# A change to a kernel

A Trainium2 kernel in raw Bass. Each change is traced through the code before it is run; then its result is given, and at the end why.

## The inputs

From the reference program:

~~~python
D_MODEL = 1024
BATCH = 1
SEQ = 1024
DEPTH = 1
DEC_BATCH = 8
DEC_SEQ = 8
PAST_LEN = 1024
PAGE_SIZE = 128
HEAD_DIM = 64
MIX_WIDTH = D_MODEL
N_HEADS = MIX_WIDTH // HEAD_DIM
H_A = N_HEADS // 2
R_A = 4
G_A = H_A // R_A
H_B = N_HEADS - H_A
ROT_DIM = HEAD_DIM // 4
ROPE_THETA = 500000.0
CMP_STRIDE = 16
CMP_LEN = 2 * CMP_STRIDE
CMP_HID = 2 * HEAD_DIM
SLC_BLK = 64
SLC_TOP = 16
N_LOCAL = 2
FORCE_BONUS = 1.0e4
WIN_A = 512
DIL_PAIRS = ((128, 1), (512, 4), (2048, 16))
DIL_MAX = 2048
Q_BLK = 128
WIN_PAD = -(-WIN_A // Q_BLK) * Q_BLK
CONV_W = 3
D_FF = ((8 * D_MODEL // 3 + 255) // 256) * 256
EPS = 1e-6
TINY = 1e-30
SCALE = HEAD_DIM ** -0.5
SPLITS = (H_A * HEAD_DIM, 2 * G_A * HEAD_DIM, 2 * G_A * HEAD_DIM, 2 * G_A * HEAD_DIM, 3 * H_A, H_B * HEAD_DIM, 2 * H_B * HEAD_DIM)
IN_DIM = sum(SPLITS)
kernel_name = 'hybrid_nsa_dilated_convglu_step'
~~~

The reference program's inputs, by name, type and shape:

~~~text
x_prompt: float32 [1, 1024, 1024]
x_sample: float32 [8, 8, 1024]
cache_cmp: float32 [80, 128, 2, 2, 64]
cache_slc: float32 [80, 128, 2, 2, 64]
state_win: float32 [8, 512, 2, 2, 64]
state_dil: float32 [8, 1024, 2, 8, 64]
state_conv: float32 [8, 2, 2816]
page_table: int32 [8, 8]
g_attn: float32 [1024]
w_in: float32 [1024, 2840]
gq_a: float32 [64]
gk_cmp: float32 [64]
gk_slc: float32 [64]
gk_win: float32 [64]
gq_b: float32 [64]
gk_b: float32 [64]
pe_cmp_k: float32 [32, 64]
w1_cmp_k: float32 [2048, 128]
w2_cmp_k: float32 [128, 64]
pe_cmp_v: float32 [32, 64]
w1_cmp_v: float32 [2048, 128]
w2_cmp_v: float32 [128, 64]
w_o: float32 [1024, 1024]
g_ffn: float32 [1024]
w_gate: float32 [1024, 2816]
w_up: float32 [1024, 2816]
conv_w: float32 [3, 2816]
conv_b: float32 [2816]
w_down: float32 [2816, 1024]
~~~

## The kernel

This version passes the check below. Parts that the changes do not touch are left out, as marked.

~~~python
from contextlib import ExitStack
import numpy as np
import concourse.bass as bass
from concourse import mybir
F32 = mybir.dt.float32
F32R = mybir.dt.float32r
I32 = mybir.dt.int32
U32 = mybir.dt.uint32
ALU = mybir.AluOpType
ACT = mybir.ActivationFunctionType
AX = mybir.AxisListType.X
P = 128
D = 1024
SEQ = 1024
DB = 8
DT = 8
PAST = 1024
NS = DB * DT
E = 64
HA = 8
HB = 8
GA = 2
RA = HA // GA
# ... lines 24 to 28 left out
PAGES = PAST // PAGE
WIN = 512
# ... lines 31 to 34 left out
KC = D // P
# ... lines 36 to 40 left out
class Chain:
    def __init__(self, eng, sem):
        self.eng, self.sem, self.n, self.i, self.per = eng, sem, 0, None, 0
# ... lines 44 to 49 left out
    def enter(self, i, per, first=0):
        self.n -= first * per
# ... lines 52 to 57 left out
GROUPS = [
# ... lines 59 to 66 left out
STEPS = TILES + 1
TAIL = TILES // 2 - 1
PIECES = 4 * DB
def copy_past(eng, t, o, n, past_out):
    i, rows = n // 4, slice(n % 4 * (PAST // 4), (n % 4 + 1) * (PAST // 4))
    flat = lambda x: x.rearrange("s c h e -> (s c h e)").rearrange("(p n) -> p n", p=P)
    eng.dma_start(flat(o["dil_sample"][i, rows]), flat(t["state_dil"][i, rows])).then_inc(past_out, 16)
def copy_window(eng, t, o, scratch, past_out):
    rows = WIN - DT
    src = t["state_win"][:, DT:WIN].rearrange("b s c g e -> b (s c g e)").rearrange("b (p n) -> b p n", p=rows // 8)
    dst = o["win_sample"][:, 0:rows].rearrange("b s c g e -> b (s c g e)").rearrange("b (p n) -> b p n", p=rows // 8)
    eng.dma_start(dst, src).then_inc(past_out, 16)
    eng.dma_start(o["win_sample"][:, rows:WIN].rearrange("b s c g e -> b s (c g e)"),
                  scratch["kvw"][SEQ:TOK, :].rearrange("(b s) n -> b s n", b=DB)).then_inc(past_out, 16)
def project(nc, t, o, scratch, const, pages):
    with ExitStack() as ctx:
        sb = lambda name, shape, dt=F32: ctx.enter_context(nc.sbuf_tensor(name, shape, dt))
        ps = lambda name, shape: ctx.enter_context(nc.psum_tensor(name, shape, F32))
        sem = lambda name: ctx.enter_context(nc.semaphore(name))
        ident = const.ident
        x_at = lambda n: (pages.second[:], pages.third)[n % 4 // 2].rearrange("p (a n) -> p a n", a=2)[:, n % 2, :]
# ... lines 88 to 94 left out
        epst = sb("p_eps", [P, 1])
        raw = pages.first[:].rearrange("p (c n) -> p c n", c=KC)
        w_hi = [sb(f"p_whi{k}", [P, KC, 512], F32R) for k in range(2)]
# ... lines 98 to 106 stand in the diff
        ra = sb("p_ra", [P, 8 * ROT])
        rb = sb("p_rb", [P, 8 * ROT])
        pt = [ps(f"p_pt{k}", [P, D]) for k in range(2)]
# ... lines 110 to 135 left out
        def rows(i):
            return NS if isinstance(i, int) and i == SAMPLE else P
        def tokens(i, k):
            if isinstance(i, int):
                return slice((2 * i + k) * P, (2 * i + k) * P + rows(i))
            return bass.ds(i * (2 * P) + k * P, P)
# ... lines 142 to 163 left out
        block = ctx.enter_context(nc.Block())
        @block.sync
        def _(sp):
# ... lines 167 to 174 left out
            def load_next(G):
                sp.wait_ge(w_lo_done, KC + 4 * G)
                c1, w1 = GROUPS[G + 1][1:3]
                sp.dma_start(raw[:, :, 0:w1], t["w_in"][:, c1:c1 + w1].rearrange("(c p) n -> p c n", p=P)).then_inc(raw_in, 16)
# ... lines 179 to 181 left out
            c1 = GROUPS[0][1]
# ... lines 183 to 188 left out
            for G, (name, c0, wd, heads, _) in enumerate(GROUPS):
                if 0 < G < NG - 1:
                    load_next(G)
                def store_tile(i, k, G=G, name=name, heads=heads):
# ... lines 193 to 201 left out
                    if name in ("qa", "qb"):
                        sp.dma_start(scratch[name][tokens(i, k), :], src).then_inc(z_out[slot], 16)
                    elif name == "win_gate":
                        sp.dma_start(scratch["kvw"][tokens(i, k), :], src[:, 0:256]).then_inc(z_out[slot], 16)
                        sp.dma_start(scratch["gl"][tokens(i, k), :], src[:, 256:280]).then_inc(z_out[slot], 16)
# ... lines 207 to 232 left out
        def _(pool):
            nc.gpsimd.memset(epst[:], EPS).then_inc(eps_set, 1)
            nc.gpsimd.dma_start(pages.lane[:], t["lane"]).then_inc(pages.table_in, 16)
            nc.gpsimd.dma_start(pages.table[:], t["page_rows"]).then_inc(pages.table_in, 16)
            for c in range(0, KC, 2):
                pool.wait_ge(w_hi_done, c + 1)
                nc.gpsimd.tensor_tensor(w_lo[0][:, c, :], raw[:, c, :], w_hi[0][:, c, :].bitcast(F32), ALU.subtract).then_inc(w_lo_done, 1)
# ... lines 240 to 242 left out
            pool.wait_ge(pages.index_done, 1)
# ... lines 244 to 251 left out
        def _(act):
            act.sem_inc(z_copied, 2)
            act.wait_ge(eps_set, 1)
            def norm(n):
# ... lines 256 to 261 left out
                nc.scalar.activation(xsq[0:r, :], x_at(n)[0:r, :], ACT.Square, accum_out=xss[0:r, s]).then_inc(x_square, 1)
                act.wait_ge(x_square, n + 1)
                nc.scalar.activation(xrt[0:r, s], xss[0:r, s], ACT.Sqrt, bias=epst[0:r, :], scale=1.0 / D).then_inc(x_root, 1)
            def split_w(c0, c1):
                for c in range(c0, c1):
                    nc.scalar.activation(w_hi[0][:, c, :], raw[:, c, :], ACT.Copy).then_inc(w_hi_done, 1)
            def split_x(slot, i, k):
                r = rows(i)
                nc.scalar.activation(x_hi[:, slot, :, 0:r], xnT[:, :, tokens(i, k)], ACT.Copy).then_inc(x_hi_done, 1)
# ... lines 271 to 282 left out
            for G, (name, c0, wd, heads, _) in enumerate(GROUPS):
                def tile(i, k, G=G, heads=heads, wd=wd):
# ... lines 285 to 290 left out
                    nc.scalar.activation(z[0:r, slot, 0:wd], pz[slot][0:r, 0:wd], ACT.Copy).then_inc(z_copied, 1)
# ... lines 292 to 307 left out
                    if G + 1 < NG and k == 1:
# ... lines 309 to 311 left out
                        nc.scalar.activation(w_hi[(G + 1) % 2][:, cs, 0:w], raw[:, cs, 0:w], ACT.Copy).then_inc(w_hi_done, 1)
# ... lines 313 to 367 left out
        def _(dve):
# ... lines 369 to 375 left out
            def split_w(c):
                dve.wait_ge(w_hi_done, c + 1)
                nc.vector.tensor_tensor(w_lo[0][:, c, :], raw[:, c, :], w_hi[0][:, c, :].bitcast(F32), ALU.subtract).then_inc(w_lo_done, 1)
# ... lines 379 to 383 left out
            def split_x(slot, i, k, n):
                r = rows(i)
                dve.wait_ge(x_hi_done, n)
                nc.vector.tensor_tensor(x_lo[:, slot, :, 0:r], xnT[:, :, tokens(i, k)], x_hi[:, slot, :, 0:r].bitcast(F32),
                                        ALU.subtract).then_inc(x_lo_done, 1)
# ... lines 389 to 403 left out
            for G, (name, c0, wd, heads, grow) in enumerate(GROUPS):
                if G == 1:
# ... lines 406 to 408 left out
                    dve.wait_ge(pages.table_in, 32)
                    nc.vector.tensor_scalar(pages.index[:], pages.table[:], float(LANES), pages.lane[:, 0:1], ALU.mult, ALU.add).then_inc(pages.index_done, 1)
                def tile(i, k, G=G, heads=heads, wd=wd, grow=grow):
# ... lines 412 to 428 left out
                    if heads is not None:
# ... lines 430 to 432 left out
                        nc.vector.reduce_sum(zs3, zsq[0:r, slot, 0:a * h * E].rearrange("p (h e) -> p h e", e=E), AX).then_inc(z_reduced, 1)
                    if G + 1 < NG and k == 1:
# ... lines 435 to 437 left out
                        nc.vector.tensor_tensor(w_lo[(G + 1) % 2][:, cs, 0:w], raw[:, cs, 0:w], w_hi[(G + 1) % 2][:, cs, 0:w].bitcast(F32),
                                                ALU.subtract).then_inc(w_lo_done, 1)
# ... lines 440 to 503 left out
def tables():
# ... lines 505 to 527 left out
    rows = np.arange(P)[:, None]
    ci = rows * CMP_STRIDE
    sj = np.arange(NBLK)[None, :] * SLC_BLK
    overlap = ((ci < sj + SLC_BLK) & (ci + CMP_LEN > sj) & (rows < NCMP))
    col = np.arange(NS)[None, :]
    same = (rows // (RA * DT) == col // (RA * DT)) & (rows % DT == col % DT)
# ... lines 534 to 537 left out
def shared_constants(nc, t, ctx):
    sb = lambda name, shape: ctx.enter_context(nc.sbuf_tensor(name, shape, F32))
# ... lines 540 to 545 left out
def compress_constants(nc, t, ctx, k):
    sb = lambda name, shape: ctx.enter_context(nc.sbuf_tensor(name, shape, F32, side="right"))
# ... lines 548 to 558 left out
class Pages:
    def __init__(self, nc, ctx, held):
        sb = lambda name, shape, dt: ctx.enter_context(nc.sbuf_tensor(name, shape, dt, side="right"))
# ... lines 562 to 567 stand in the diff
        self.table_in, self.index_done, rows_in0, rows_in1 = (ctx.enter_context(nc.semaphore("k_" + x))
                                                              for x in ("table_in", "index_done", "rows_in0", "rows_in1"))
        self.rows_in = [rows_in0, rows_in1]
    def rows(self, m, i):
        if m % 2 == 0:
            return self.first[:, i * PAGES * 2 * P:(i + 1) * PAGES * 2 * P]
        return (self.second[:], self.third)[i]
    def gather(self, nc, t, m, i):
# ... lines 576 to 585 stand in the diff
    sb = lambda name, shape, dt=F32: ctx.enter_context(nc.sbuf_tensor(name, shape, dt))
    sem = lambda name: ctx.enter_context(nc.semaphore(name))
    b = Bag()
# ... lines 589 to 599 left out
    b.kv_nat = held.kv
    b.kvc_nat = sb("a_kvc_nat", [P, GA, 2, E])
    b.kd_k = sb("a_kd_k", [P, KD, 512])
    b.pages = sb("a_pages", [1, DB * PAGES], I32)
# ... lines 604 to 608 left out
class Loader:
    def __init__(self, sp, t, o, scratch, b):
        self.sp, self.t, self.b = sp, t, b
        self.dil = o["dil_prompt"].rearrange("b s c h e -> (b s) (c h e)").rearrange("(a p) n -> p a n", p=P)
        self.slc = o["slc_prompt"].rearrange("b s c g e -> (b s) (c g e)").rearrange("(a p) n -> p a n", p=P)
        self.win = scratch["kvw"][0:SEQ, :].rearrange("(a p) n -> p a n", p=P)
        self.qb, self.qa = (scratch[x][0:SEQ, :].rearrange("(a p) n -> p a n", p=P) for x in ("qb", "qa"))
# ... lines 616 to 626 left out
    def kd(self, i, c):
        dst, done = ((self.b.kd_k, self.b.kdk_in), (self.b.kd_v, self.b.kdv_in))[c]
        rows = self.t["state_dil"][i, :, c, :, :].rearrange("s h e -> s (h e)")
        far = rows[0:PAST // 2, :].rearrange("(k g r) n -> k g r n", k=2, r=16)
        for k in range(2):
            self.sp.dma_start(dst[:, k, :], far[k, :, 0:8, :]).then_inc(done, 16)
        self.sp.dma_start(dst[:, 2:KD, :], rows[PAST // 2:PAST, :].rearrange("(p j) n -> p j n", j=4)).then_inc(done, 16)
    def page(self, i, n):
        return self.sp.value_load(self.b.pages[0:1, i * PAGES + n:i * PAGES + n + 1], min_val=0, max_val=self.t["cache_slc"].shape[0] - 1)
def prepare(nc, t, o, scratch, const, b, pages):
    ident, w1, w2, peT = const.ident, const.w1, const.w2, const.peT
    JOBS = DB // 2
    PROMPT = 1
    TURNS = 3
    with ExitStack() as ctx:
        sb = lambda name, shape, dt=F32: ctx.enter_context(nc.sbuf_tensor(name, shape, dt))
        sem = lambda name: ctx.enter_context(nc.semaphore(name))
        q_new = sb("c_q_new", [P, 2, 512])
        k_new = sb("c_k_new", [NS, 512 + 2 * P])
        rows = [[pages.rows(k, i).rearrange("p (j c n) -> p j c n", j=PAGES, c=2) for i in range(2)] for k in range(2)]
# ... lines 647 to 659 left out
        rows_in = pages.rows_in
# ... lines 661 to 674 left out
        def _(sp):
            ld = Loader(sp, t, o, scratch, b)
            sp.dma_start(q_new[0:NS, 0, :], scratch["qb"][SEQ:TOK, :]).then_inc(new_in, 16)
            for g in range(GA):
                sp.dma_start(q_new[0:NS, 1, :].rearrange("p (r g e) -> p r g e", g=GA, e=E)[:, :, g, :],
                             scratch["qa"][SEQ:TOK, g * RA * E:(g + 1) * RA * E].rearrange("p (r e) -> p r e", e=E)).then_inc(new_in, 16)
# ... lines 681 to 690 left out
            sp.dma_start(b.gate_p[:], scratch["gl"][0:SEQ, :].rearrange("(a p) c -> p a c", p=P)).then_inc(gates_in, 16)
            for n in range(DB):
                sp.dma_start(b.gate_s[:, n, :], scratch["gl"][SEQ + n * DT:SEQ + (n + 1) * DT, :].rearrange("s (h c) -> h s c", c=3)).then_inc(gates_in, 16)
# ... lines 694 to 702 left out
            sp.dma_start(scratch["kvc"], kv).then_inc(kv_out, 16)
            sp.dma_start(b.pages[:], t["page_table"].rearrange("(o b) n -> o (b n)", o=1)).then_inc(b.pages_in, 16)
# ... lines 705 to 717 left out
        def _(pe):
# ... lines 719 to 722 left out
            def turn(m):
                pe.wait_ge(rows_in[m % 2], 32 * (m // 2 + 1))
# ... lines 725 to 732 left out
            def hid(m):
                final = chunk(m, len(chunks_of(m)) - 1)
                for k in range(TURNS):
                    pe.wait_ge(t_evac[(final - k) % TURNS], (final - k) // TURNS + 1)
# ... lines 737 to 745 left out
            def project_kv(m):
# ... lines 747 to 756 left out
                if m == PROMPT:
                    final = chunk(JOBS - 1, len(chunks_of(JOBS - 1)) - 1)
                    for k in range(TURNS):
                        pe.wait_ge(t_evac[(final - k) % TURNS], (final - k) // TURNS + 1)
# ... lines 761 to 904 left out
PASSES = HB + HA
# ... lines 906 to 911 left out
def base(p):
    return p * ND if p < HB else HB * ND + (p - HB) * NN
# ... lines 914 to 1023 left out
def score_banks():
# ... lines 1025 to 1030 left out
    used, at, prior = [-1, -1, -1], {}, {}
    for u in range(NU):
        n = -(-width(u) // 512)
        first = min(range(3 - n + 1), key=lambda x: (max(used[x:x + n]), x))
# ... lines 1035 to 1052 left out
def attend(nc, t, o, scratch, const, b, past_out, held):
# ... lines 1054 to 1059 left out
    with ExitStack() as ctx:
        sb = lambda name, shape, dt=F32: ctx.enter_context(nc.sbuf_tensor(name, shape, dt))
        sem = lambda name: ctx.enter_context(nc.semaphore(name))
# ... lines 1063 to 1109 left out
        acc_out = [sem(f"l_acc_out{k}") for k in range(2)]
        win_out, oT_out = sem("l_win_out"), sem("l_oT_out")
        block = ctx.enter_context(nc.Block())
        waited = {}
        def need(eng, event, value):
            if waited.get((id(eng), id(event)), 0) < value:
                waited[id(eng), id(event)] = value
                eng.wait_ge(event, value)
# ... lines 1118 to 1146 left out
        def _(sp):
            ld = Loader(sp, t, o, scratch, b)
            sp.dma_start(o["win_prompt"].rearrange("b s c g e -> (b s) (c g e)"), scratch["kvw"][SEQ - WIN:SEQ, :]).then_inc(win_out, 16)
# ... lines 1150 to 1162 left out
            def store(p):
                row = 512 + p * E if p < HB else (p - HB) % RA * P + (p - HB) // RA * E
                sp.wait_ge(o_free, TOTAL[p, 2] + 1)
                sp.dma_start(scratch["oTp"][row:row + E, :], acc[p % 2 * E:(p % 2 + 1) * E, :]).then_inc(acc_out[p % 2], 16)
            for s in stages():
                p, at = pass_at(s)
                for j, cols in ((4, slice(0, SEQ // 2)), (2, slice(SEQ // 2, SEQ))):
                    if s == UNIT["d", HB - 1, j] + 1:
                        done(sp, masked, s - 1)
                        sp.dma_start(masks[:, cols], t["masks"][:, M_SLC + cols.start:M_SLC + cols.stop]).then_inc(mask_in, 16)
                for kind, n in split_at[s - 1] if s >= 0 else ():
                    if kind == "Q" and n + 2 < PASSES:
# ... lines 1175 to 1180 left out
                for e in turn_at[s]:
# ... lines 1182 to 1187 left out
                    if e[0] == "ksw" and e[2] == 2 and e[1] + 1 < PASSES:
# ... lines 1189 to 1191 left out
                if u is not None and sample(u):
# ... lines 1193 to 1196 left out
                    if kind == "sl" and q + 1 < PASSES:
                        filled(sp, "pv", u)
                        load_v(q + 1 - HB)
                    if kind == "sw" and q + 1 < PASSES:
                        filled(sp, "pv", u)
                        load_wv(q + 1 - HB)
                if s == base(PASSES - 1) + 2:
                    need(sp, v_kept, 12)
                    for c in range(2):
                        for dst, src in w_o_rows(t, c):
                            sp.dma_start(held.w(c)[dst, :], src).then_inc(held.w_in[c], 16)
                if s == base(HB):
                    load_v(0)
# ... lines 1210 to 1215 stand in the diff
            store(PASSES - 1)
            emptied(sp, ("pv", UNIT["sw", PASSES - 1, 0]))
            sp.dma_start(scratch["oT"], oT_s[:]).then_inc(oT_out, 16)
            for k in range(2):
                sp.wait_ge(acc_out[k], 16 * (PASSES // 2))
# ... lines 1221 to 1223 left out
        def _(pool):
# ... lines 1225 to 1227 left out
            def split(kind, n):
                if kind == "Q":
                    need(pool, q_hi, n + 1)
                    nc.gpsimd.tensor_tensor(q_split[:, :, E:2 * E], b.q_nat[:, n % 2], q_split[:, :, 0:E].bitcast(F32), ALU.subtract).then_inc(q_lo, 1)
                elif kind == "K":
                    need(pool, k_hi, n + 1)
                    nc.gpsimd.tensor_tensor(k_split[:, :, E:2 * E], b.kv_nat[:, n % 2, :, 0, :], k_split[:, :, 0:E].bitcast(F32), ALU.subtract).then_inc(k_lo, 1)
                elif kind == "V":
                    if BEFORE[n] is not None:
                        need(pool, pv_done, last_job(BEFORE[n]) + 1)
                    if n == 11:
                        filled(pool, "pv", UNIT["sd", HB - 1, 0])
                    need(pool, b.kv_in[n % 2], 32 * (n // 2 + 1))
                    nc.gpsimd.tensor_copy(v_held[slot_of(n)], b.kv_nat[:, n % 2, :, 1, :]).then_inc(v_kept, 1)
                else:
                    need(pool, c_hi, n + 1)
                    nc.gpsimd.tensor_tensor(c_split[:, n, E:2 * E], b.kvc_nat[0:NS, n, 0, :], c_split[:, n, 0:E].bitcast(F32), ALU.subtract)
                    nc.gpsimd.tensor_tensor(vc_split[:, n, E:2 * E], b.kvc_nat[:, n, 1, :], vc_split[:, n, 0:E].bitcast(F32), ALU.subtract).then_inc(c_lo, 1)
            def norm(u):
# ... lines 1247 to 1253 left out
                if sample(u):
# ... lines 1255 to 1258 left out
                    elif kind == "sc":
# ... lines 1260 to 1269 left out
            for s in stages():
# ... lines 1271 to 1275 left out
                if u is not None and UNITS[u][0] == "c":
                    done(pool, masked, u)
                    e = e_ring[:, u % E_SLOTS, 0:TILES * NS].rearrange("p (a n) -> p a n", n=NS)
                    nc.gpsimd.tensor_tensor(e, e, c_min[:].unsqueeze(2).to_broadcast([P, TILES, NS]), ALU.subtract).then_inc(c_shifted, 1)
# ... lines 1280 to 1293 left out
        def _(pe):
# ... lines 1295 to 1376 left out
            def pv(u):
                kind, p, j = UNITS[u]
                i = sample_of(p)
                if kind in "dlw":
# ... lines 1381 to 1388 left out
                    first = kind != "w"
# ... lines 1390 to 1639 left out
        def _(dve):
# ... lines 1641 to 1698 left out
            def take_low(u):
                for n in range(prompt_chunks(u)):
                    need(dve, hi_done, PART[u, n] + 1)
                    nc.vector.tensor_tensor(pc[NS:P, n * 512:(n + 1) * 512], t_ps[CH["tr", u, n] % RING][0:NS, :],
                                            pc[0:NS, n * 512:(n + 1) * 512].bitcast(F32), ALU.subtract).then_inc(taken["v"], 1)
# ... lines 1704 to 1754 left out
            for s in stages():
# ... lines 1756 to 1762 left out
                if u is not None:
                    if sample(u):
                        take_sample(u)
                    elif UNITS[u][0] == "c":
# ... lines 1767 to 1769 left out
                for e in turn_at[s]:
                    if e[0] in ("ot", "sel1", "sel2"):
                        choose(e)
                    elif not by_act(e):
# ... lines 1774 to 1778 left out
                if u is not None and UNITS[u][0] in "dw" and UNITS[u][2] % 2 == 0:
                    kind, p, j = UNITS[u]
                    n = TOTAL[p, j]
                    need(dve, o_copied, n + 1)
                    if j == 6 and p >= 2:
                        need(dve, acc_out[p % 2], 16 * (p // 2))
# ... lines 1785 to 1788 left out
HALF = D // 2
PARTS = [(0, 384), (384, 384), (768, 320)]
KEPT = (CONV_W - 1) * (1 + DB)
GATE, UP = 1, 0
STATE_ROWS = [P, P, (CONV_W - 1) * DB * CHUNKS - 2 * P]
def finish(nc, t, o, scratch, past_out, held):
    with ExitStack() as ctx:
        sem = lambda name: ctx.enter_context(nc.semaphore(name))
        ps = lambda name, shape: ctx.enter_context(nc.psum_tensor(name, shape, F32))
        sb = lambda name, shape, dt=F32: ctx.enter_context(nc.sbuf_tensor(name, shape, dt))
        ident = sb("f_ident", [P, P])
        x = sb("f_x", [P, STEPS, D])
        h_hi = sb("f_h_hi", [P, KC, TOK], F32R)
        h_lo = sb("f_h_lo", [P, KC, TOK], F32R)
        past = sb("m_past", [P, CHUNKS, (CONV_W - 1) * DB])
# ... lines 1804 to 1810 stand in the diff
            w_lo = sb("o_w_lo", [P, KC, D], F32R)
            gain = sb("o_gain", [P, D])
            ss = sb("o_ss", [P, 2])
# ... lines 1814 to 1819 stand in the diff
        sb = lambda name, shape, dt=F32: ctx.enter_context(nc.sbuf_tensor(name, shape, dt))
        raw_gu = sb("m_raw_gu", [P, 2, KC, P])[:]
        rows_a = raw_gu.rearrange("p m c n -> p (m c n)")
        gu_hi = [sb("m_gu_hi0", [P, 2, KC, P], F32R)]
        gu_lo = [sb("m_gu_lo0", [P, 2, KC, P], F32R)]
        gu_hi.append(sb("m_gu_hi1", [P, 2, KC, P], F32R))
# ... lines 1826 to 1832 stand in the diff
        kept = sb("m_kept", [P, CHUNKS, KEPT])
        ext_s = sb("m_ext_s", [P, DB, CONV_W - 1 + DT])
        ext = sb("m_ext", [P, CONV_W - 1 + SEQ])
        g_lo = sb("m_g_lo", [P, 2, SEQ], F32R)
        g_s = sb("m_g_s", [P, 2, NS])
        ph = ps("o_ph", [P, D])
        py = [ps(f"o_py{k}", [P, D]) for k in range(3)]
        bank = lambda pair, n: pair[:, n * 512:(n + 1) * 512]
        pa, pu = [bank(py[k], 0) for k in range(2)], [bank(py[k], 1) for k in range(2)]
        pd = [bank(ph, 0), bank(ph, 1), bank(py[2], 0)]
# ... lines 1843 to 1849 stand in the diff
        squared, rooted, h_ready = sem("o_squared"), sem("o_rooted"), sem("o_h_ready")
        h_turned, h_hi_done, h_lo_done = sem("o_h_turned"), sem("o_h_hi_done"), sem("o_h_lo_done")
        (taps_in, state_in, state_turned, past_done, wd_in, gu_hi_done, gu_lo_done, wd_hi_done, wd_lo_done, filled, copied,
# ... lines 1853 to 1859 left out
        block = ctx.enter_context(nc.Block())
        def tile_rows(n):
            return NS if n == TILES else P
        def tokens(n):
            return slice(n * P, n * P + tile_rows(n))
        chunks = lambda ap: ap.rearrange("p (c q) -> p c q", c=KC)
        o_cols = scratch["oTp"].rearrange("(c p) n -> p c n", p=P)
        def load_rows(eng, n):
            src = o_cols[:, :, tokens(n)] if n < TILES else scratch["oT"]
            eng.dma_start(rows[:, n % 2, :, 0:tile_rows(n)], src).then_inc(rows_in[n % 2], 16)
# ... lines 1870 to 1877 left out
            return slice(2 * i + k, 2 * i + k + 1)
        def loop_pairs(eng, body):
            for i in range(PAIRS):
# ... lines 1881 to 1888 stand in the diff
            sp.dma_start(ident[:], t["ident"]).then_inc(const_in, 16)
            sp.dma_start(gain[:], t["g_ffn"]).then_inc(const_in, 16)
            flat = t["state_conv"].rearrange("b w (c p) -> (b w c) p", p=P)
# ... lines 1892 to 1895 left out
            for n in range(STEPS):
                if n >= 2:
                    sp.wait_ge(x_in[n % 2], 16 * (n // 2))
                if n < TILES:
                    sp.wait_ge(w_lo_done, n + 1)
                    sp.dma_start(x[:, n, :], t["x_prompt"][0, n * P:(n + 1) * P, :]).then_inc(x_in[n % 2], 16)
# ... lines 1902 to 1914 stand in the diff
                rows = slice(at, at + 2 * P)
                sp.dma_start(raw_d, t["w_down"][rows, :].rearrange("(k p) n -> p k n", p=P)).then_inc(wd_in, 16)
            load_gu(0, 0)
            sp.wait_ge(y_added, STEPS)
            sp.dma_start(x[NS:P, TILES, 0:HALF], x[0:NS, TILES, HALF:D]).then_inc(x_moved, 16)
            sp.wait_ge(y_filled, STEPS)
            load_wd(0)
            def body(i, more):
# ... lines 1923 to 1929 left out
                if i == 9:
                    copy_window(sp, t, o, scratch, past_out)
# ... lines 1932 to 1947 left out
            for src, cols in (rows_a, slice(0, 2 * D)), (raw_d.rearrange("p k n -> p (k n)")[:, 0:DFF - 2 * D], slice(2 * D, DFF)):
                sp.dma_start(o["conv_prompt"].rearrange("b w f -> (b w) f")[:, cols], src[0:CONV_W - 1]).then_inc(y_out, 16)
                sp.dma_start(o["conv_sample"].rearrange("b w f -> (b w) f")[:, cols], src[CONV_W - 1:KEPT]).then_inc(y_out, 16)
# ... lines 1951 to 1953 left out
        def _(pool):
            nc.gpsimd.memset(epst[:], EPS).then_inc(eps_set, 1)
            pool.wait_ge(y_filled, STEPS)
            nc.gpsimd.memset(ext[:, 0:CONV_W - 1], 0.0).then_inc(zeroed, 1)
        @block.tensor
        def _(pe):
            o_products = ((o_hi, w_hi), (o_hi, w_lo), (o_lo, w_hi))
            def product(n, c, half, j, first, final):
# ... lines 1962 to 1968 stand in the diff
                if n > 0:
                    pe.wait_ge(h_lo_done, n)
# ... lines 1971 to 1980 stand in the diff
                    if c == KC - 1:
                        last.then_inc(y_filled, 1)
            pe.wait_ge(const_in, 32)
            pe.wait_ge(state_in, 16 * len(STATE_ROWS))
            for j, r in enumerate(STATE_ROWS):
# ... lines 1986 to 1992 stand in the diff
                    for j in range(3):
                        for c in range(KC):
                            last = product(n, c, half, j, j == 0 and c == 0, j == 2 and c == KC - 1)
                last.then_inc(y_filled, 1)
# ... lines 1997 to 2001 left out
            def part(i, q):
# ... lines 2003 to 2005 left out
                elif q == 0:
# ... lines 2007 to 2009 left out
                for m, bank in (GATE, pa), (UP, pu):
                    if q % 3 == 0:
                        pe.wait_ge(gu_lo_done, i * 4 + 2 * k + {GATE: 1, UP: 2}[m])
                    for j, (ws, hs) in enumerate(products):
                        for c in range(KC):
                            last = nc.tensor.matmul(bank[q % 2][:, 0:w], ws[k][:, m, c, :], hs[:, c, t0:t0 + w], start=(j == 0 and c == 0), stop=(j == 2 and c == KC - 1))
                last.then_inc(filled, 1)
            def down(i, units):
                for d in units:
# ... lines 2019 to 2026 left out
                    if tile == TILES:
                        for k in range(2):
                            for x in range(2):
                                last = nc.tensor.matmul(down_bank(i, d)[x * NS:(x + 1) * NS, :], g_s[:, k, :], raw_d[:, k, x * HALF:(x + 1) * HALF],
# ... lines 2031 to 2038 left out
            def body(i, first, last):
                for q in range(NP):
                    part(i, q)
                    if first and q == 0:
                        turn_h(STEPS - 1)
                    if not first and q in DOWN_AFTER:
# ... lines 2045 to 2055 left out
                last.then_inc(kept_turned, 1)
        @block.scalar
        def _(act):
# ... lines 2059 to 2067 stand in the diff
                act.wait_ge(h_turned, n + 1)
                nc.scalar.activation(h_hi[:, :, tokens(n)], chunks(ph[:])[:, :, 0:r], ACT.Copy).then_inc(h_hi_done, 1)
            def square(n):
# ... lines 2071 to 2076 left out
                nc.scalar.activation(root[0:r, k], ss[0:r, k], ACT.Sqrt, bias=epst[0:r, :], scale=1.0 / D).then_inc(rooted, 1)
            def split_gu(i, k, m):
                act.wait_ge(gu_in[m], 16 * (2 * i + k + 1))
                if i == 0 and k == 0:
# ... lines 2081 to 2089 stand in the diff
            act.wait_ge(state_turned, 1)
            square(0)
            split_o(3)
            square(1)
            for n in range(2, STEPS):
                split_h(n - 2)
                if n == STEPS - 1:
                    split_gu(0, 0, GATE)
                square(n)
                if n + 2 < STEPS:
                    split_o(n + 2)
            split_gu(0, 0, UP)
            split_h(STEPS - 2)
            split_h(STEPS - 1)
            def split_g(i, q):
                k, t0, w = q // 3, PARTS[q % 3][0], prompt_width(q)
                act.wait_ge(g_made, i * NP + (q + 1))
                nc.scalar.activation(g_hi[:, k, t0:t0 + w], gated[q % 2][:, 0:w], ACT.Copy).then_inc(g_hi_done, 1)
            act.wait_ge(zeroed, 1)
            act.wait_ge(past_done, 1)
            def body(i, first, last):
                for q in range(NP):
# ... lines 2112 to 2114 left out
                    if first and q == 0:
# ... lines 2116 to 2118 left out
                    ins = nc.scalar.activation(ext[:, CONV_W - 1 + t0:CONV_W - 1 + t0 + wp], a[:, 0:wp], ACT.Copy)
                    if wp < w:
                        a_s = a[:, wp:w].rearrange("p (b s) -> p b s", s=DT)
                        nc.scalar.activation(ext_s[:, :, 0:CONV_W - 1], past[:, chunk_in(i, k), :].rearrange("p a (b w) -> p (a b) w", w=CONV_W - 1), ACT.Copy)
                        ins = nc.scalar.activation(ext_s[:, :, CONV_W - 1:], a_s, ACT.Copy)
                    ins.then_inc(copied, 1)
                    if wp < w:
                        nc.scalar.activation(kept[:, chunk_in(i, k), 0:CONV_W - 1], a[:, wp - CONV_W + 1:wp].unsqueeze(1), ACT.Copy)
                        nc.scalar.activation(kept[:, chunk_in(i, k), CONV_W - 1:KEPT].rearrange("p a (b w) -> p (a b) w", w=CONV_W - 1),
                                             a_s[:, :, DT - CONV_W + 1:], ACT.Copy)
                    act.wait_ge(convolved, i * NP + (q + 1))
                    nc.scalar.activation(c, c, ACT.Silu).then_inc(silu_done, 1)
                    if q == 0:
                        if not first:
                            split_g(i - 1, NP - 1)
                        split_gu(i, 1, GATE)
                        split_gu(i, 1, UP)
                    else:
                        if not first and q <= 3:
# ... lines 2138 to 2140 left out
                    if q == 3 and not last:
                        split_gu(i + 1, 0, GATE)
                        split_gu(i + 1, 0, UP)
                    if q == (3 if last else 4):
                        act.wait_ge(wd_in, i * 16 + 16)
                        nc.scalar.activation(wd_hi[:], raw_d, ACT.Copy).then_inc(wd_hi_done, 1)
                    if last and q == 3:
                        split_g(i, 3)
            loop_pairs(act, body)
            split_g(PAIRS - 1, NP - 1)
        @block.vector
# ... lines 2152 to 2158 stand in the diff
                dve.wait_ge(h_hi_done, n + 1)
                nc.vector.tensor_tensor(h_lo[:, :, tok], chunks(ph[:])[:, :, 0:r], h_hi[:, :, tok].bitcast(F32), ALU.subtract).then_inc(h_lo_done, 1)
            def add_x(n):
                r, k = tile_rows(n), slice(n % 2, n % 2 + 1)
                dve.wait_ge(x_in[n % 2], 16 * (n // 2 + 1))
                dve.wait_ge(y_filled, n + 1)
                nc.vector.tensor_tensor(x[0:r, n, :], py[n % 3][0:r, :], x[0:r, n, :], ALU.add).then_inc(y_added, 1)
# ... lines 2166 to 2168 left out
                nc.vector.scalar_tensor_tensor(out=hn[0:r, n % 2, :], in0=x[0:r, n, :], scalar=rroot[0:r, k], in1=gain[0:r, :],
                                               op0=ALU.mult, op1=ALU.mult).then_inc(h_ready, 1)
            def split_gu(i, k, m):
# ... lines 2172 to 2180 stand in the diff
            dve.wait_ge(state_turned, 1)
            nc.vector.tensor_copy(past[:], ph[:, 0:CHUNKS * 16].rearrange("p (n c) -> p c n", c=CHUNKS)).then_inc(past_done, 1)
            dve.wait_ge(const_in, 32)
            add_x(0)
            split_o(3)
            add_x(1)
            for n in range(2, STEPS):
                split_h(n - 2)
                if n == STEPS - 1:
                    split_gu(0, 0, GATE)
                add_x(n)
                if n + 2 < STEPS:
                    split_o(n + 2)
            split_gu(0, 0, UP)
# ... lines 2195 to 2197 left out
            def split_g(i, q):
                k, t0, w = q // 3, PARTS[q % 3][0], prompt_width(q)
                dve.wait_ge(g_hi_done, i * NP + (q + 1))
                nc.vector.tensor_tensor(g_lo[:, k, t0:t0 + w], gated[q % 2][:, 0:w], g_hi[:, k, t0:t0 + w].bitcast(F32), ALU.subtract).then_inc(g_lo_done, 1)
# ... lines 2202 to 2209 left out
            def body(i, first, last):
                for q in range(NP):
# ... lines 2212 to 2223 left out
                    if not first:
# ... lines 2225 to 2230 left out
                    if not first and q == 0:
                        split_g(i - 1, NP - 1)
                    if not first:
# ... lines 2234 to 2236 left out
                    if q == 0:
                        split_gu(i, 1, GATE)
# ... lines 2239 to 2242 left out
                    if q == (3 if last else 4):
                        dve.wait_ge(wd_hi_done, i + 1)
                        nc.vector.tensor_tensor(wd_lo[:], raw_d, wd_hi[:].bitcast(F32), ALU.subtract).then_inc(wd_lo_done, 1)
# ... lines 2246 to 2276 left out
SCRATCH = {"qa": (TOK, HA * E), "qb": (TOK, HB * E), "kvw": (TOK, 2 * GA * E), "gl": (TOK, 3 * HA), "kvc": (NS, 2, GA, E),
           "oTp": (D, SEQ), "oT": (P, KC, NS)}
def build(nc, t, o):
    scratch = {n: nc.dram_tensor("scratch_" + n, s, F32, kind="Internal").ap() for n, s in SCRATCH.items()}
    with ExitStack() as outer:
        past_out = outer.enter_context(nc.semaphore("past_out"))
        held = Held(nc, outer)
        with ExitStack() as ctx:
            const = shared_constants(nc, t, ctx)
            with ExitStack() as early:
                compress_constants(nc, t, early, const)
                pages = Pages(nc, early, held)
# ... lines 2289 to 2317 left out
~~~

## The check

Each version is built for the chip and then run in the instruction-level simulator with its race detector on. The run must end, and the outputs must be finite and agree with the reference within bounds. A version can fail by a data race, a semaphore race, a deadlock, NaN or inf, wrong values, a read of memory that it has not written, or a refusal by the build. The simulator fills memory that was never written with NaN and refuses most reads of bytes that still belong to an earlier tile.

## Change 1, to the kernel above

~~~diff
--- before.py
+++ after.py
@@ -98,9 +98,8 @@
         w_lo = [sb(f"p_wlo{k}", [P, KC, 512], F32R) for k in range(2)]
         x_hi = sb("p_xhi", [P, 2, KC, P], F32R)
         x_lo = sb("p_xlo", [P, 2, KC, P], F32R)
-        z = sb("p_z", [P, 2, 512])
-        zsq = sb("p_zsq", [P, 2, 512])
-        xsq = zsq[:].rearrange("p a n -> p (a n)")
+        xsq = pages.sums[:, 1].rearrange("p c q -> p (c q)")
+        z, zsq = (pages.sums[:, k].rearrange("p c q -> p (c q)").rearrange("p (a n) -> p a n", a=2) for k in range(2))
         zss = sb("p_zss", [P, 2, 8])
         zrt = sb("p_zrt", [P, 2, 8])
         zrr = sb("p_zrr", [P, 2, 8])
@@ -562,6 +561,7 @@
         self.first = sb("k_first", [P, 2 * PAGES * 2 * P], F32)
         self.second = sb("k_second", [P, PAGES * 2 * P], F32)
         self.third = held.kv[:].rearrange("p s a x n -> p (s a x n)")
+        self.sums = held.sums
         self.table = sb("k_table", [P, DB], I32)
         self.index = sb("k_index", [P, DB], U32)
         self.lane = sb("k_lane", [P, 1], F32)
@@ -576,10 +576,13 @@
         src = t["cache_cmp"].rearrange("b (l p) c g e -> (b l) (p c g e)", l=LANES)
         n = 2 * m + i
         nc.gpsimd.indirect_dma_start(self.rows(m, i), None, src, bass.IndirectOffsetOnAxis(self.index[:, n:n + 1], 0)).then_inc(self.rows_in[m % 2], 16)
+LATE = RA - 1
 class Held:
     def __init__(self, nc, ctx):
         self.kv = ctx.enter_context(nc.sbuf_tensor("a_kv_nat", [P, 2, TILES, 2, E], F32, side="right"))
+        self.sums = ctx.enter_context(nc.sbuf_tensor("o_rows", [P, 2, KC, P], F32, side="right"))
         self.w_in = [ctx.enter_context(nc.semaphore(f"o_w_in{c}")) for c in range(KC)]
+        self.rows_in = [ctx.enter_context(nc.semaphore(f"o_rows_in{k}")) for k in range(2)]
     def w(self, c):
         return self.kv[:, c].rearrange("p a x n -> p (a x n)")
 def attention_buffers(nc, ctx, held):
@@ -1210,6 +1213,13 @@
                     load_wv(0)
                 if p > 0 and at == LAG_V + 1:
                     store(p - 1)
+                if s == base(PASSES - 1) + 10:
+                    for k in range(2):
+                        need(sp, acc_out[k], 16 * (PASSES // 2 - k))
+                    cols = scratch["oTp"].rearrange("(c p) n -> p c n", p=P)
+                    for n in range(2):
+                        for at_c, c0, c1 in ((0, 0, LATE), (LATE, LATE + 1, KC)):
+                            sp.dma_start(held.sums[:, n, at_c:at_c + c1 - c0, :], cols[:, c0:c1, n * P:(n + 1) * P]).then_inc(held.rows_in[n], 16)
                 if s < NU and p >= HB and at in (7, 17):
                     done(sp, masked, s)
                     copy_past(sp, t, o, 2 * (p - HB) + (at == 17), past_out)
@@ -1804,7 +1814,6 @@
         taps = sb("m_taps", [P, CHUNKS, 4])
         with ExitStack() as half:
             sb = lambda name, shape, dt=F32: half.enter_context(nc.sbuf_tensor(name, shape, dt))
-            rows = sb("o_rows", [P, 2, KC, P])
             o_hi = sb("o_o_hi", [P, 2, KC, P], F32R)
             o_lo = sb("o_o_lo", [P, 2, KC, P], F32R)
             w_hi = sb("o_w_hi", [P, KC, D], F32R)
@@ -1814,6 +1823,7 @@
             root = sb("o_root", [P, 2])
             rroot = sb("o_rroot", [P, 2])
             epst = sb("o_eps", [P, 1])
+        rows = held.sums
         w_raw = [held.w(c) if c < 2 else x[:, c, :] for c in range(KC)]
         hn = held.kv[:].rearrange("p s a x n -> p s (a x n)")
         state = hn[:, 0, 0:len(STATE_ROWS) * P].rearrange("p (j n) -> p j n", n=P)
@@ -1826,7 +1836,7 @@
         gu_lo.append(sb("m_gu_lo1", [P, 2, KC, P], F32R))
         wd_hi = sb("m_wd_hi", [P, 2, D], F32R)
         wd_lo = sb("m_wd_lo", [P, 2, D], F32R)
-        raw_d = sb("m_raw_d", [P, 2, D])[:]
+        raw_d = rows[:].rearrange("p k c q -> p k (c q)")
         conv = [sb("m_conv", [P, 512])[:], hn[:, 1, 0:512]]
         gated = [sb("m_gated", [P, 512])[:], hn[:, 1, 512:D]]
         g_hi = sb("m_g_hi", [P, 2, SEQ], F32R)
@@ -1843,7 +1853,7 @@
         const_in, eps_set, o_chain = sem("o_const_in"), sem("o_eps_set"), sem("o_vchain")
         x_in = [sem(f"o_x_in{k}") for k in range(2)]
         w_in = held.w_in
-        rows_in = [sem(f"o_rows_in{k}") for k in range(2)]
+        rows_in, late_in = held.rows_in, sem("o_late_in")
         w_hi_done, w_lo_done = sem("o_w_hi_done"), sem("o_w_lo_done")
         o_hi_done, o_lo_done = sem("o_o_hi_done"), sem("o_o_lo_done")
         y_filled, y_added = sem("o_y_filled"), sem("o_y_added")
@@ -1881,8 +1891,8 @@
                 body(i, i == 0, i == PAIRS - 1)
         @block.sync
         def _(sp):
-            load_rows(sp, 0)
-            load_rows(sp, 1)
+            for n in range(2):
+                sp.dma_start(rows[:, n, KC - 1, :], o_cols[:, LATE, tokens(n)]).then_inc(late_in, 16)
             for c in range(2, KC):
                 for dst, src in w_o_rows(t, c):
                     sp.dma_start(x[dst, c, :], src).then_inc(w_in[c], 16)
@@ -1902,13 +1912,13 @@
                 else:
                     sp.dma_start(x[0:NS, n, :], t["x_sample"].rearrange("b s d -> (b s) d")).then_inc(x_in[n % 2], 16)
                 if n + 2 < STEPS:
-                    sp.wait_ge(o_lo_done, n + 1)
+                    sp.wait_ge(o_lo_done, max(3, n + 2))
                     load_rows(sp, n + 2)
             def load_gu(i, k):
                 cols = slice((2 * i + k) * P, (2 * i + k + 1) * P)
                 for m, name in (GATE, "w_gate"), (UP, "w_up"):
                     if i == 0 and k == 0:
-                        sp.wait_ge(o_lo_done, {GATE: STEPS - 1, UP: STEPS}[m])
+                        sp.wait_ge(o_lo_done, {GATE: STEPS, UP: STEPS + 1}[m])
                     sp.dma_start(raw_gu[:, m], t[name][:, cols].rearrange("(c p) n -> p c n", p=P)).then_inc(gu_in[m], 16)
             def load_wd(i):
                 at = i * 2 * P
@@ -1962,7 +1972,8 @@
                 r = tile_rows(n)
                 a, w = o_products[j]
                 hs = slice(half * HALF, (half + 1) * HALF)
-                return nc.tensor.matmul(py[n % 3][0:r, hs], a[:, n % 2, c, 0:r], w[:, c, hs], start=first, stop=final)
+                x = c if n >= 2 or c < LATE else KC - 1 if c == LATE else c - 1
+                return nc.tensor.matmul(py[n % 3][0:r, hs], a[:, n % 2, x, 0:r], w[:, c, hs], start=first, stop=final)
             def turn_h(n):
                 r = tile_rows(n)
                 pe.wait_ge(h_ready, n + 1)
@@ -1971,10 +1982,13 @@
                 for c in range(KC):
                     last = nc.tensor.transpose(ph[:, c * P:c * P + r], hn[0:r, n % 2, c * P:(c + 1) * P], ident[0:r, 0:r])
                 last.then_inc(h_turned, 1)
-            pe.wait_ge(o_lo_done, 2)
             for c in range(KC):
                 pe.wait_ge(w_lo_done, c + 1)
                 for n in range(2):
+                    if c == 0:
+                        pe.wait_ge(o_lo_done, n + 1)
+                    elif c == LATE and n == 0:
+                        pe.wait_ge(o_lo_done, 3)
                     for half in range(2):
                         for j in range(3):
                             last = product(n, c, half, j, c == 0 and j == 0, c == KC - 1 and j == 2)
@@ -1986,7 +2000,7 @@
                 last = nc.tensor.transpose(ph[:, j * P:j * P + r], state[0:r, j, :], ident[0:r, 0:r])
             last.then_inc(state_turned, 1)
             for n in range(2, STEPS):
-                pe.wait_ge(o_lo_done, n + 1)
+                pe.wait_ge(o_lo_done, n + 2)
                 if n >= 3:
                     pe.wait_ge(y_added, n - 2)
                 for half in range(2):
@@ -2059,9 +2073,8 @@
             act.wait_ge(eps_set, 1)
             def split_o(n):
                 r = tile_rows(n)
-                act.wait_ge(rows_in[n % 2], 16 * (n // 2 + 1))
-                if n >= 2:
-                    act.wait_ge(y_filled, n - 1)
+                act.wait_ge(rows_in[n % 2], 16 * (n // 2 + 2))
+                act.wait_ge(y_filled, n - 1)
                 nc.scalar.activation(o_hi[:, n % 2, :, 0:r], rows[:, n % 2, :, 0:r], ACT.Copy).then_inc(o_hi_done, 1)
             def split_h(n):
                 r = tile_rows(n)
@@ -2081,9 +2094,12 @@
                     act.wait_ge(y_filled, {GATE: STEPS - 1, UP: STEPS}[m])
                 nc.scalar.activation(gu_hi[k][:, m], raw_gu[:, m], ACT.Copy).then_inc(gu_hi_done, 1)
             for c in range(KC):
-                if c == 2:
-                    split_o(0)
-                    split_o(1)
+                if c < 2:
+                    act.wait_ge(rows_in[c], 32)
+                    nc.scalar.activation(o_hi[:, c, 0:KC - 1, :], rows[:, c, 0:KC - 1, :], ACT.Copy).then_inc(o_hi_done, 1)
+                if c == LATE:
+                    act.wait_ge(late_in, 32)
+                    nc.scalar.activation(o_hi[:, :, KC - 1, :], rows[:, :, KC - 1, :], ACT.Copy).then_inc(o_hi_done, 1)
                 act.wait_ge(w_in[c], 16 * len(w_o_rows(t, c)))
                 nc.scalar.activation(w_hi[:, c, :], w_raw[c], ACT.Copy).then_inc(w_hi_done, 1)
             split_o(2)
@@ -2152,7 +2168,7 @@
         def _(dve):
             def split_o(n):
                 r = tile_rows(n)
-                dve.wait_ge(o_hi_done, n + 1)
+                dve.wait_ge(o_hi_done, n + 2)
                 nc.vector.tensor_tensor(o_lo[:, n % 2, :, 0:r], rows[:, n % 2, :, 0:r], o_hi[:, n % 2, :, 0:r].bitcast(F32), ALU.subtract).then_inc(o_lo_done, 1)
             def split_h(n):
                 r, tok = tile_rows(n), tokens(n)
@@ -2172,9 +2188,12 @@
                 dve.wait_ge(gu_hi_done, i * 4 + 2 * k + {GATE: 1, UP: 2}[m])
                 nc.vector.tensor_tensor(gu_lo[k][:, m], raw_gu[:, m], gu_hi[k][:, m].bitcast(F32), ALU.subtract).then_inc(gu_lo_done, 1)
             for c in range(KC):
-                if c == 2:
-                    split_o(0)
-                    split_o(1)
+                if c < 2:
+                    dve.wait_ge(o_hi_done, c + 1)
+                    nc.vector.tensor_tensor(o_lo[:, c, 0:KC - 1, :], rows[:, c, 0:KC - 1, :], o_hi[:, c, 0:KC - 1, :].bitcast(F32), ALU.subtract).then_inc(o_lo_done, 1)
+                if c == LATE:
+                    dve.wait_ge(o_hi_done, 3)
+                    nc.vector.tensor_tensor(o_lo[:, :, KC - 1, :], rows[:, :, KC - 1, :], o_hi[:, :, KC - 1, :].bitcast(F32), ALU.subtract).then_inc(o_lo_done, 1)
                 dve.wait_ge(w_hi_done, c + 1)
                 nc.vector.tensor_tensor(w_lo[:, c, :], w_raw[c], w_hi[:, c, :].bitcast(F32), ALU.subtract).then_inc(w_lo_done, 1)
             split_o(2)
~~~

### Trace

1. Hunks in order.
   - `project`: `z`, `zsq`, `xsq` become views of `pages.sums`.
   - `Pages`: gains `self.sums`.
   - `Held`: adds `o_rows` [P,2,KC,P] (8192 bytes per partition, right side), `rows_in`, and `LATE = 3`.
   - `attend` sync: at `base(15)+10`, waits on `acc_out` and makes two loads per slot into `held.sums`.
   - `finish`: `rows` leaves the `half` stack, `raw_d` becomes a view of it, and `late_in` is new.
   - `finish` sync: late loads and new `o_lo_done` thresholds for `load_rows` and `load_gu`.
   - PE: slot index `x` and new waits.
   - ACT and DVE: head splits of seven chunks, then a late split, with shifted counts.

2. Project views. `sums[:, 0]` and `sums[:, 1]` hold 1024 floats each, reshaped to [P,2,512]. Old `xsq` was all of `zsq`, and new `xsq` is all of `sums[:, 1]`, so the aliasing matches. Writers and readers keep their names. Closed.

3. Could the early load in `attend` read rows of `oTp` not yet stored? `store(p)` uses `row = ... (p - HB) % RA * P + (p - HB) // RA * E`. Pass 15 gives 3*128+64 = 448, which is chunk 3; pass 14 gives 2*128+64 = 320, chunk 2. The loads take chunks 0..2 into positions 0..2 and 4..7 into positions 3..6, omitting chunk 3. The waits are `16 * (8 - k)`: `acc_out[0]` at 128 covers even passes 0..14, and `acc_out[1]` at 112 covers odd passes 1..13. Each is the full count of its stores, so data has landed. Closed, provided `store(14)` at `at == LAG_V + 1` precedes stage +10 on the same queue; `LAG_V` is in omitted lines.

4. Does chunk 3 arrive before use? The first sync instructions in `finish` load chunk `LATE` of tiles 0 and 1 into position 7, raising `late_in` to 32. `attend` sync ends on `acc_out[k]` at 128 for both k. ACT waits `late_in` 32 and splits position 7 at c=3. PE maps c=0,1,2 to itself, c=3 to 7, c=4..7 to 3..6. That agrees with the load layout.

5. Counts. `rows_in[0]`: 32 from `attend`, then 48 at n=2, 64 at n=4, 96 at n=8; the wait `16 * (n // 2 + 2)` gives 48, 64, 96. `rows_in[1]`: 48 at n=3, 80 at n=7. `o_hi_done` and `o_lo_done`: 1, 2, late 3, then `split_o(n)` is n+2, so n=2 is 4, n=7 is 9, n=8 is 10. DVE waits n+2 and PE waits n+2. Reload: n=0 and n=1 wait 3, n=2 waits 4 (`split_o(2)`), n=6 waits 8 (`split_o(6)`). Slots are released by the right split.

6. Deadlock at the head? Sync issues late loads and all `w_in` loads for c=2..7 before its first `o_lo_done` wait. ACT at c=3 needs only `late_in` and `w_in[3]`; DVE follows; PE at c=0 needs 1 and 2, and at c=3 needs 3. None of these waits depends on a later PE action. Closed.

7. `raw_d` on `rows`: `load_wd(0)` follows `y_filled` at STEPS=9. Tile 8's matmuls waited `o_lo_done` 10, so the last reader of `rows` is done. Closed.

8. What else did removing `rows` from `half` move? `half` allocates in order and its bytes are reused from `raw_gu` onward. Before, by offset in KiB: `rows` 0-8, `o_hi` 8-16, `o_lo` 16-24, `w_hi` 24-56. The reusing tensors were `raw_gu` 0-8, `gu_hi[0]` 8-16, `gu_lo[0]` 16-24. So `raw_gu` lay exactly on `rows`, and `load_gu(0, 0)` correctly waited only for `o_lo_done`, the last reader of `rows`. Now `half` starts with `o_hi` 0-8, then `o_lo` 8-16 and `w_hi` 16-48, while `raw_gu` is still 0-8. `raw_gu` therefore lies on `o_hi`.

9. Does the new wait protect `o_hi`? `sp.wait_ge(o_lo_done, {GATE: STEPS, UP: STEPS + 1}[m])` gives 9 for GATE. GATE = 1, so `raw_gu[:, 1]` is bytes 4-8 KiB, `o_hi` slot 1. Count 9 is the DVE low split of tile 7. PE tile 7 begins after `pe.wait_ge(o_lo_done, n + 2)`, also 9, and then reads `a[:, n % 2, x, 0:r]`, which is `o_hi` slot 1, in products j=0 and j=1. The DMA write and matmul reads are released by the same count. UP waits 10 and writes slot 0, which PE tile 8 reads after the same count 10.

10. Might something earlier on the sync queue hold the DMA back? Printed sync waits for n=7 and n=8 are `x_in[n % 2]` and `w_lo_done`, both about the x loads. Lines before `load_gu(0, 0)` show no `y_filled` wait; `sp.wait_ge(y_added, STEPS)` comes after it. Nothing orders PE's tile 7 and 8 reads before the writes.

11. The next shifted pair: `gu_hi[0]` is now on `o_lo`, guarded by `y_filled` 8 for slot 1 and 9 for slot 0, which fits. `gu_lo[0]` at 16-24 is now on `w_hi` chunks 0 and 1. The DVE writes `gu_lo[0][:, 1]` (chunk 1, 20-24 KiB) after `gu_hi_done` 1, which stands on `y_filled` 8 only. PE tile 8 then still reads `w_hi[:, 1, hs]`. DVE queue order places this split after `split_h(6)` and before `add_x(8)`, so `y_filled` 9 is not awaited either. This is a second unordered pair.

12. Space: `finish` trades `rows` and `raw_d` for one held buffer; `project` trades `z` and `zsq`. `attend` and `prepare` grow by 8 KiB, and their totals cannot be formed from printed lines.

13. Weighing: the early load, chunk map and counters hold. The shifted overlay is unprotected on every schedule: the `load_gu(0, 0)` GATE write into `o_hi` slot 1 against tile 7's matmul reads, then the UP and `gu_lo[0]` cases. A build refusal for space and the unseen `LAG_V` remain lesser risks. The race detector is expected to report a data race.

Verdict before the run: it fails with a data race (chance of passing: 7 in 100).

### Result

The version failed with a data race.

~~~text
RaceCondition: Single-core race (core 0)
READ(o_o_hi) without proper synchronization with prior op WRITE(m_raw_gu) that updates m_gu_in1 to 16, but this READ only waited on m_gu_in1 >= 0. The prior op is SDMA packets on HWDGE queue of SP (qSPDynamicHW) engines 0,1,2,3,4,5,6,7,8,9,10,11,12,13,14,15 (#426 on engine 0).
Prior Instruction I-14946 :  SP DMACopy wait:S[o_o_lo_done]>=9 out=[dt.float32@m_raw_gu_set+1024:[[2048, 128], [128, 8], [1, 128]]] in=[dt.float32@in_w_gate_set:[[2816, 128], [360448, 8], [1, 128]]] queue=qSPDynamicHW mode=Copy oob_is_err=True cce_op=AluOpType.bypass single_packet=False ant_dge_precooked=True  update:S[m_gu_in1]+=16
Current Instruction I-15510 :  PE Matmult wait:S[o_y_added]>=5 out=[dt.float32@o_py1_set:[[1024, 128], [1, 512]]] in=[dt.float32r@o_w_hi_set:[[8192, 128], [1, 512]], dt.float32r@o_o_hi_set+1024:[[2048, 128], [1, 128]]] start_tensor_calc=True stop_tensor_calc=False tile_size=(128, 128) tile_position=(0, 0) 
Prior Instruction Traceback:
  File 
~~~

## Trying a fix

Steps 8 and 9 found it: I-14946, released at `o_o_lo_done` 9, writes `m_raw_gu` half 1 over `o_o_hi` slot 1, which tile 7's I-15510 still reads. Placing `raw_gu` on `rows`, and `raw_d` back in its own tensor, also restores the pairing that step 11 saw broken.

~~~diff
--- before.py
+++ after.py
@@ -1829,5 +1829,5 @@
         state = hn[:, 0, 0:len(STATE_ROWS) * P].rearrange("p (j n) -> p j n", n=P)
         sb = lambda name, shape, dt=F32: ctx.enter_context(nc.sbuf_tensor(name, shape, dt))
-        raw_gu = sb("m_raw_gu", [P, 2, KC, P])[:]
+        raw_gu = rows[:]
         rows_a = raw_gu.rearrange("p m c n -> p (m c n)")
         gu_hi = [sb("m_gu_hi0", [P, 2, KC, P], F32R)]
@@ -1837,5 +1837,5 @@
         wd_hi = sb("m_wd_hi", [P, 2, D], F32R)
         wd_lo = sb("m_wd_lo", [P, 2, D], F32R)
-        raw_d = rows[:].rearrange("p k c q -> p k (c q)")
+        raw_d = sb("m_raw_d", [P, 2, D])[:]
         conv = [sb("m_conv", [P, 512])[:], hn[:, 1, 0:512]]
         gated = [sb("m_gated", [P, 512])[:], hn[:, 1, 512:D]]
~~~

`raw_gu` slots 1 and 0 fall on `rows` slots 1 and 0, whose last readers raise `o_lo_done` to 9 and 10. `gu_hi[0]` and `gu_lo[0]` return to `o_hi` and `o_lo`, and `raw_d` to the start of `w_lo`, as before the change. The two 8192-byte tensors trade places, so the total stays. A fault behind the first race, in left-out uses of these buffers, is the remaining risk, and a small one. Chance of passing: 92 in 100.

The patched version passed the check.

The run confirms that the printed overlay was the fault and that space suffices; the version was not run on a chip. The patch cures it and adds no wait. The early loads stay; what it gives up is `raw_d` sharing the held buffer, now used by `raw_gu`. Mending the waits instead would take `y_filled` in `load_gu(0, 0)` and, unless left-out lines already order it, 9 before the DVE writes `gu_lo[0][:, 1]`. Neither of the two hunks was tested alone.

## Why change 1 failed

The deciding rule is in the code and the message: a count that frees one buffer does not free its neighbour. Before the change `m_raw_gu` lay on `rows`, whose last reader is the low split that `o_lo_done` counts, and `gu_hi[0]` and `gu_lo[0]` lay on `o_hi` and `o_lo` behind `y_filled` 8 and 9.

The Trainium skill's architecture page says engines synchronize only through semaphores and that unsynced access is a real hazard. A chip could therefore multiply by gate weights in place of the attention rows (not run).

The trace in hindsight. The forecast was right. Steps 8 to 10 decided it, and they hold: the shifted offsets, the shared count 9, and the lack of any other wait. In step 11 the overlay of `gu_lo[0][:, 1]` on `w_hi` chunk 1 recounts correctly, but calling it a second unordered pair went beyond the printed lines. The DVE's `split_h(6)` waits for `h_hi_done` 7, which follows `turn_h(6)` on PE, and the place of that call is left out. If it stands after tile 8's matmuls, the write is ordered after their reads. The message does not name this pair; the patched version lacks it, since `gu_lo[0]` lies on `o_lo` there. The result settles step 12's space doubt, because the failing version was built and simulated. Step 3 rested on the left-out value of `LAG_V`; the patched version keeps those loads and passes, which supports the order in the simulator.

To carry over. When a buffer leaves a stack whose bytes later allocations reuse, recompute which old buffer each later one covers, and check that its first write is ordered after the last use of that buffer, not only of the one that used to lie there.
